# A change to a kernel

A Trainium2 kernel in Tile. Each change is traced through the code before it is run; then its result is given, and at the end why.

## The inputs

From the reference program:

~~~python
D_MODEL = 1024
BATCH = 1
SEQ = 128
DEPTH = 2
DEC_BATCH = 1
DEC_SEQ = 256
PAST_LEN = 128
GRID_W = 64
N_HEADS = 8
N_KV_HEADS = 2
HEAD_DIM = 64
GROUP = N_HEADS // N_KV_HEADS
ATTN_W = N_HEADS * HEAD_DIM
KV_W = N_KV_HEADS * HEAD_DIM
WINDOW = 128
BLOCK = 128
CONV_CH = D_MODEL // 4
CONV_K = 31
FNET_GROUPS = 4
FNET_CH = D_MODEL // 4
FNET_GC = FNET_CH // FNET_GROUPS
N_BRANCH = 3
N_IN = ATTN_W + 2 * KV_W + 2 * CONV_CH + FNET_CH + N_BRANCH * D_MODEL
D_FF = int(math.ceil(8 * D_MODEL / 3 / 128)) * 128
FFN_K = 3
ROPE_THETA = 10000.0
ALPHA = (2 * DEPTH) ** 0.25
BETA = (8 * DEPTH) ** -0.25
NEG_INF = -1e30
LN_EPS = 1e-6
SPLITS = (ATTN_W, ATTN_W + KV_W, ATTN_W + 2 * KV_W, ATTN_W + 2 * KV_W + 2 * CONV_CH,
          ATTN_W + 2 * KV_W + 2 * CONV_CH + FNET_CH)
kernel_name = "hybrid_diffusion_prefix_step"
_drawn_inputs = setup_inputs
def setup_inputs(seed: int = 0) -> dict:
    key = jax.random.key(seed)
    ks = jax.random.split(key, 32)
    def nrm(k, shape, scale):
        return jax.random.normal(k, shape, jnp.float32) * scale
    L = DEPTH
    return {
        "x_prompt": nrm(ks[0], (BATCH, SEQ, D_MODEL), 1.0),
        "x_sample": nrm(ks[1], (DEC_BATCH, DEC_SEQ, D_MODEL), 1.0),
        "cache_k": nrm(ks[2], (DEC_BATCH, DEPTH, PAST_LEN, N_KV_HEADS, HEAD_DIM), 1.0),
        "cache_v": nrm(ks[3], (DEC_BATCH, DEPTH, PAST_LEN, N_KV_HEADS, HEAD_DIM), 1.0),
        "c": nrm(ks[4], (DEC_BATCH, D_MODEL), 1.0),
        "c_ctx": nrm(ks[5], (D_MODEL,), 1.0),
        "w_mod": nrm(ks[6], (L, D_MODEL, 6 * D_MODEL), 0.5 * D_MODEL ** -0.5),
        "b_mod": nrm(ks[7], (L, 6 * D_MODEL), 0.02),
        "w_in": nrm(ks[8], (L, D_MODEL, N_IN), D_MODEL ** -0.5),
        "b_in": nrm(ks[9], (L, N_IN), 0.02),
        "sink": nrm(ks[10], (L, N_HEADS), 0.5),
        "w_attn_o": nrm(ks[11], (L, ATTN_W, D_MODEL), ATTN_W ** -0.5),
        "conv_w": nrm(ks[12], (L, CONV_K, CONV_CH), CONV_K ** -0.5),
        "conv_b": nrm(ks[13], (L, CONV_CH), 0.02),
        "conv_ln_g": 1.0 + nrm(ks[14], (L, CONV_CH), 0.02),
        "conv_ln_b": nrm(ks[15], (L, CONV_CH), 0.02),
        "w_conv_o": nrm(ks[16], (L, CONV_CH, D_MODEL), CONV_CH ** -0.5),
        "w_fnet": nrm(ks[17], (L, FNET_CH, D_MODEL), FNET_CH ** -0.5),
        "b_fnet": nrm(ks[18], (L, D_MODEL), 0.02),
        "w_o": nrm(ks[19], (L, D_MODEL, D_MODEL), BETA * D_MODEL ** -0.5),
        "ln1_g": 1.0 + nrm(ks[20], (L, D_MODEL), 0.02),
        "ln1_b": nrm(ks[21], (L, D_MODEL), 0.02),
        "w_up": nrm(ks[22], (L, D_MODEL, 2 * D_FF), D_MODEL ** -0.5),
        "ffn_conv_w": nrm(ks[23], (L, FFN_K, 2 * D_FF), FFN_K ** -0.5),
        "ffn_conv_b": nrm(ks[24], (L, 2 * D_FF), 0.02),
        "w_down": nrm(ks[25], (L, D_FF, D_MODEL), BETA * D_FF ** -0.5),
        "ln2_g": 1.0 + nrm(ks[26], (L, D_MODEL), 0.02),
        "ln2_b": nrm(ks[27], (L, D_MODEL), 0.02),
    }
def setup_inputs(seed=0):
    import zlib
    import numpy as np
    out = dict(_drawn_inputs(seed))
    spreads = {}
    factors = {'cache_k': 8.0,
     'cache_v': 8.0,
     'b_in': 3.12,
     'sink': 49.464,
     'conv_b': 8.0,
     'conv_ln_g': 51.835,
     'conv_ln_b': 47.172,
     'b_fnet': 36.325,
     'ffn_conv_b': 8.0}
    for name, (base, spread) in spreads.items():
        noise = np.random.default_rng([zlib.crc32(name.encode()), seed]).standard_normal(out[name].shape)
        drawn = base * np.exp(spread * noise) if base else spread * noise
        out[name] = __import__('jax').numpy.asarray(drawn.astype(out[name].dtype))
    for name, factor in factors.items():
        out[name] = (out[name] * factor).astype(out[name].dtype)
    return out
~~~

## The kernel

This version passes the check below. Parts that the changes do not touch are left out, as marked.

~~~python
import math
import numpy as np
import concourse.bass as bass
import concourse.tile as tile
from concourse import mybir
from concourse._compat import with_exitstack
from concourse.masks import make_identity
F32 = mybir.dt.float32
F32R = mybir.dt.float32r
AF = mybir.ActivationFunctionType
ALU = mybir.AluOpType
AX = mybir.AxisListType
P = 128
D = 1024
KD = D // P
DEPTH = 2
LAT = 256
CTX = 128
NTOK = LAT + CTX
GAP = 2
NPAD = NTOK + GAP
NH, NKV, HD = 8, 2, 64
CONV_K = 31
HALF = CONV_K // 2
DFF = 2816
KF = DFF // P
ALPHA = (2 * DEPTH) ** 0.25
EPS = 1e-6
NEG = -1e30
C_Q, C_K, C_CONV, C_F, C_G = 0, 512, 768, 1280, 1536
UP_S = HALF
UP_P = HALF + LAT + HALF
UP_W = UP_P + CTX + HALF
CV_P = LAT + HALF
CV_W = CV_P + CTX
def constants():
    pos = np.arange(LAT)
    row = (pos // 64).astype(np.float32)
    col = (pos % 64).astype(np.float32)
    inv = (np.float32(10000.0) ** (-np.arange(16, dtype=np.float32) / np.float32(16))).astype(np.float32)
    ang = np.concatenate([row[:, None] * inv, col[:, None] * inv], axis=-1).astype(np.float32)
    cos, sin = np.cos(ang.astype(np.float64)), np.sin(ang.astype(np.float64))
    rope = np.stack([cos, sin], 1).reshape(2, P, 2, 32).transpose(1, 0, 2, 3)
    q = np.arange(P)[:, None]
    j = np.arange(P)[None, :]
    mask = np.zeros((P, 2, 384), np.float32)
    mask[:, 0, 128:256] = np.where(j <= q, 0.0, NEG)
    mask[:, 1, 0:128] = np.where(j >= q, 0.0, NEG)
    def dft(n):
        a = 2.0 * np.pi * ((np.arange(n)[:, None] * np.arange(n)[None, :]) % n) / n
        return np.cos(a), np.sin(a)
    c, s = dft(LAT)
    ds = np.concatenate([c[:P, 0::2], s[:P, 0::2], c[:P, 1::2], s[:P, 1::2]], 1) / math.sqrt(LAT * 64)
    c, s = dft(CTX)
    dp = np.concatenate([c, s], 1) / math.sqrt(CTX * 64)
    c, s = dft(64)
    dg = np.concatenate([c, -s])
    f = lambda a: np.ascontiguousarray(a, dtype=np.float32)
    flat = lambda a: a.reshape(P, -1)
    return {"k_att": f(np.concatenate([flat(rope), flat(mask)], 1)),
            "k_dft": f(np.concatenate([flat(ds), dp, dg], 1))}
def f32(ap):
    return ap.bitcast(F32)
class Net:
    BUFS = {"raw": 3, "whi": 5, "wlo": 5, "hT": 2, "r": 18, "s4": 8, "s2": 8, "g": 19, "sm": 28,
            "cv": 2, "col": 2, "kk": 3, "cst": 2, "md": 2}
    def __init__(self, ctx, tc, a):
        self.tc, self.nc, self.a = tc, tc.nc, a
        self.sb = ctx.enter_context(tc.tile_pool(name="sb", bufs=1))
        self.ps = ctx.enter_context(tc.tile_pool(name="ps", bufs=1, space=bass.MemoryType.PSUM))
        self.dr = ctx.enter_context(tc.tile_pool(name="dr", bufs=1, space=bass.MemoryType.DRAM))
        self.n = 0
        self.modcol, self.bmod, self.colsets = {}, {}, {}
        self.gate_sums = []
    def t(self, tag, shape, dtype=F32):
        self.n += 1
        return self.sb.tile(shape, dtype, tag=tag, name=f"{tag}{self.n}", bufs=self.BUFS[tag])
    def const(self, nm, shape):
        return self.sb.tile(shape, F32, tag=nm, name=nm, bufs=1)
    def s4(self):
        return self.t("s4", [P, D])
    def s2(self):
        return self.t("s2", [P, 512])
    def g(self):
        return self.t("g", [P, NPAD])
    def r(self):
        return self.t("r", [P, NPAD], F32R)
    def kk(self):
        return self.t("kk", [P, P])
    def sm(self, w):
        return self.t("sm", [P, 16])[:, :w]
    def psum(self, tag="ps"):
        self.n += 1
        return self.ps.tile([P, 512], F32, tag=tag, name=f"{tag}{self.n}", bufs={"ps": 2, "acc": 6}[tag])
    def load(self, dst, src):
        self.nc.sync.dma_start(dst, src)
    WARM = 30
    def busy(self, n):
        ps = self.psum()
        for i in range(n):
            self.nc.tensor.matmul(ps[:, 0:P], self.zeros, self.zeros, start=i == 0, stop=i == n - 1)
    def setup(self):
        nc, a = self.nc, self.a
# ... lines 104 to 107 left out
        make_identity(nc, self.ident)
        self.mhalf = self.const("mhalf", [P, 1])
        nc.gpsimd.memset(self.mhalf, -0.5)
        self.zero2 = self.const("zero2", [P, 2 * KD])
        nc.gpsimd.memset(self.zero2, 0.0)
        self.cpad = self.const("cpad", [P, KD, 32])
        nc.gpsimd.memset(self.cpad, 0.0)
        ct, ch = self.kk()[0:2 * KD, :], self.kk()[0:2 * KD, :]
        self.load(ct, a["c2"])
        nc.vector.tensor_scalar(ch, ct, 0.5, None, op0=ALU.mult)
        nc.scalar.activation(ct, ch, AF.Tanh)
        nc.vector.scalar_tensor_tensor(ch, ct, 1.0, ch, op0=ALU.add, op1=ALU.mult)
        pt = self.psum()
        nc.tensor.transpose(pt[:, 0:2 * KD], ch, self.ident[0:2 * KD, 0:2 * KD])
        nc.vector.tensor_copy(
            self.cpad[:, :, 0:2], pt[:, 0:2 * KD].rearrange("p (v k) -> p k v", v=2))
        self.cscr = self.dr.tile([2, D], F32, tag="cscr", name="cscr", bufs=1)
        self.silu = ch
        self.gscr = self.dr.tile([DEPTH, 2, 2, D], F32, tag="gscr", name="gscr", bufs=1)
        self.xscr = self.dr.tile([3, P, D], F32, tag="xscr", name="xscr", bufs=1)
    def setup_late(self):
        nc, a = self.nc, self.a
        nc.sync.dma_start(self.cscr.rearrange("v (k p) -> (v k) p", p=P), self.silu)
        att = self.const("att", [P, 128 + 768])
        self.load(att, a["k_att"])
        self.rope = att[:, 0:128].rearrange("p (t s c) -> p t s c", t=2, s=2)
        self.mask = att[:, 128:896].rearrange("p (t k) -> p t k", t=2)
        self.kT = [[self.sb.tile([P, 512], F32R, tag=f"kT{v}{i}", name=f"kT{v}{i}", bufs=1) for i in range(2)]
                   for v in range(NKV)]
        self.upad = [self.const(f"upad{i}", [P, UP_W]) for i in range(2)]
        for u in self.upad:
            nc.gpsimd.memset(u, 0.0)
    def halves(self, parts):
        out = []
        for raw in parts:
            shp = [P, 1024]
            hi, lo = self.t("whi", shp, F32R), self.t("wlo", shp, F32R)
            if len(raw.shape) == 3:
                hi, lo = (x.rearrange("p (k c) -> p k c", k=raw.shape[1]) for x in (hi, lo))
            self.nc.scalar.copy(hi, raw)
            self.nc.vector.tensor_tensor(lo, raw, f32(hi), op=ALU.subtract)
            out.append((hi, lo))
        return out
    def raw(self, w):
        r = self.t("raw", [P, 2048]).rearrange("p (k c) -> p k c", k=w.shape[1])
        self.load(r, w)
        return r
    def col_halves(self, raw):
        w = raw.shape[2] // 2
        return [raw[:, :, 0:w], raw[:, :, w:2 * w]]
    def mm3(self, ps, lh, ll, rh, rl, first, last):
        mm = self.nc.tensor.matmul
        mm(ps, lh, rh, start=first, stop=False)
        mm(ps, lh, rl, start=False, stop=False)
        mm(ps, ll, rh, start=False, stop=last)
    def ws_tile(self, hT, w, n=NTOK):
        ps = self.psum()[:, 0:n]
        for k in range(KD):
            self.mm3(ps, w[0][:, k, :], w[1][:, k, :], hT[0][:, k, 0:n], hT[1][:, k, 0:n], k == 0, k == KD - 1)
        return ps
    MODS = {"A": 0, "B": 1, "G": 2}
    STRIDE = 2
    def mod_products(self, ps, src, ks, n):
        for k in reversed(ks):
            for i in reversed(range(4)):
                self.nc.tensor.matmul(ps[32 * i:32 * i + 32, 0:n], self.cpad[:, k, :], src[k, i],
                                      start=ks[0] == 0 and k == ks[-1], stop=ks[-1] == KD - 1 and k == ks[0])
    def mod_first(self, l, s):
        src = {}
        for u in range(2):
            r = self.t("raw", [P, 2048]).rearrange("p (j k c) -> p j k c", j=2, k=4)
            self.load(r, self.a["w_mod0"][s, u])
            for j in range(2):
                for kk in range(4):
                    for i in range(2):
                        src[4 * u + kk, 2 * j + i] = r[:, j, kk, i * P:i * P + P]
        yield
        ps = self.psum("ps")
        for k in range(KD):
            self.mod_products(ps, src, [k], P)
        self.mod_columns(l, "A", ps, P, 2 * s, "ps")
        yield
    def mod_stream(self, groups):
        steps = [(l, kind, k) for l, kind in groups for k in range(0, KD, self.STRIDE)]
        src = {}
        def fetch(l, kind, k0):
            for k in range(k0, k0 + self.STRIDE):
                w = self.a["w_mod"][l, self.MODS[kind], k].rearrange("p j (i c) -> p (j i) c", c=512)
                for i in range(4):
                    src[k, i] = self.s2()
                    self.load(src[k, i], w[:, i])
        fetch(*steps[0])
        yield
        for n, (l, kind, k0) in enumerate(steps):
            if k0 == 0:
                ps = self.psum("acc")
            self.mod_products(ps, src, range(k0, k0 + self.STRIDE), 512)
            if k0 + self.STRIDE == KD:
# ... lines 206 to 212 left out
    def mod_gates(self, l, ps):
        nc, a, n = self.nc, self.a, 512
        row = self.s2()
        nc.gpsimd.memset(row, 0.0)
        r4 = row.rearrange("(j i r) c -> j i r c", r=32, j=2)
        for v in range(2):
            for j in range(2):
                self.load(r4[j, :, v, :], a["b_g"][l, j].rearrange("(i c) -> i c", c=n))
        nc.vector.tensor_tensor(row, ps, row, op=ALU.add)
        for v in range(2):
            for j in range(2):
                nc.sync.dma_start(self.gscr[l, j, v].rearrange("(i c) -> i c", c=n), r4[j, :, v, :])
# ... lines 225 to 247 left out
        def fetch(i):
            n, k = tiles[i]
            l, kind, j = units[n]
            self.load(w[i % 2], self.a["w_modr"][l, self.MODS[kind], j, k])
# ... lines 252 to 270 left out
    def gate_rows(self, tag):
        nc = self.nc
        for l, j, cols in self.gate_sums:
            pt = self.psum(tag)[0:2 * KD, 0:P]
            nc.tensor.transpose(pt, cols, self.ident)
            row = self.kk()[0:2 * KD, :]
            nc.scalar.copy(row, pt)
            nc.sync.dma_start(self.gscr[l, j].rearrange("v (k p) -> (v k) p", p=P), row)
        self.gate_sums = []
    def paced(self, units, slots):
        steps = self.mod_rows(units) if units else iter(())
        need, done = len(units) * KD + 1, [0, 0]
        def step():
            done[0] += 1
            while done[1] * slots < need * done[0]:
                done[1] += 1
                next(steps, None)
        return step
    def gate_bc(self, l, j):
        out = []
        for v in range(2):
            t = self.s4()
            self.load(t, self.gscr[l, j, v].partition_broadcast(P))
            out.append(t)
        return out
    def bcast(self, src):
        t = self.s4()
        self.load(t, src.partition_broadcast(P))
        return t
    def columns(self, l):
        nc, a = self.nc, self.a
        st = self.s2()
        self.load(st.rearrange("r (j p) -> r j p", j=4), a["par"][l])
        pt = self.psum()
        for j in range(4):
            nc.tensor.transpose(pt[:, j * P:(j + 1) * P], st[:, j * P:(j + 1) * P], self.ident)
        c = self.t("cst", [P, 4, P])
        nc.vector.tensor_copy(c.rearrange("p j r -> p (j r)"), pt)
        half = lambda ap: nc.vector.tensor_scalar(ap, ap, 0.5, None, op0=ALU.mult)
        half(c[:, 0, 2:28])
        half(c[:, 0, 30:34])
# ... lines 312 to 315 left out
        for g in (1, 4):
            nc.vector.tensor_scalar(self.bmod[l][:, g], self.bmod[l][:, g], 1.0, None, op0=ALU.add)
        self.modcol[l] = self.t("md", [P, 4, 2, KD])
        self.colsets[l] = {
            "b_conv": c[:, 0, 0:4], "b_gate": c[:, 0, 4:28], "conv_b": c[:, 0, 28:30],
# ... lines 321 to 323 left out
    def stats(self, src, w):
        nc = self.nc
        n = max(1, w // 512)
        st = self.sm(16)
        s3 = st[:, 0:6 * n].rearrange("p (n s) -> p n s", s=6)
        for i in range(n):
            nc.vector.bn_stats(s3[:, i, :], src[:, i * (w // n):(i + 1) * (w // n)])
        mv = self.sm(16)
        nc.vector.bn_aggr(mv[:, 0:2], s3)
        nc.vector.tensor_scalar(mv[:, 2:3], mv[:, 1:2], EPS, None, op0=ALU.add)
        nc.gpsimd.tensor_tensor(mv[:, 3:4], mv[:, 2:3], self.mhalf, op=ALU.pow)
        return mv[:, 0:1], mv[:, 3:4]
    def norm(self, dst, src, w):
        mu, rstd = self.stats(src, w)
        self.nc.vector.tensor_scalar(dst, src, mu, rstd, op0=ALU.subtract, op1=ALU.mult)
    def norm_act(self, dst, src, total):
        nc = self.nc
        c = self.sm(4)
        nc.vector.tensor_scalar(c[:, 0:1], total, -1.0 / D, None, op0=ALU.mult)
        nc.scalar.activation(dst, src, AF.Square, bias=c[:, 0:1], accum_out=c[:, 1:2])
        nc.vector.tensor_scalar(c[:, 1:2], c[:, 1:2], 1.0 / D, EPS, op0=ALU.mult, op1=ALU.add)
        nc.gpsimd.tensor_tensor(c[:, 2:3], c[:, 1:2], self.mhalf, op=ALU.pow)
        nc.vector.tensor_tensor(c[:, 3:4], c[:, 0:1], c[:, 2:3], op=ALU.mult)
        nc.scalar.activation(dst, src, AF.Identity, bias=c[:, 3:4], scale=c[:, 2:3])
    def to_hT(self, l, which, t, k0, nk, xhat, tag):
        nc = self.nc
        mc = self.modcol[l]
        v = 0 if t == 2 else 1
        p3 = self.psum(tag)[:, 0:nk * P].rearrange("p (k c) -> p k c", k=nk)
        for i in range(nk):
            nc.tensor.transpose(p3[:, i, :], xhat[:, (k0 + i) * P:(k0 + i + 1) * P], self.ident)
        h3 = self.s2()[:, 0:nk * P].rearrange("p (k c) -> p k c", k=nk)
        for i in range(nk):
            k = k0 + i
            sh = mc[:, 2 * which, v, k:k + 1]
            sc = mc[:, 2 * which + 1, v, k:k + 1]
            if nk < 4 and i % 2:
                nc.vector.tensor_scalar(h3[:, i, :], p3[:, i, :], sc, sh, op0=ALU.mult, op1=ALU.add)
            else:
                nc.scalar.activation(h3[:, i, :], p3[:, i, :], AF.Identity, bias=sh, scale=sc)
        return h3
    def split_hT(self, t, k0, nk, h3, hT, gap):
        o = t * P + (gap if t == 2 else 0)
        hs, ls = (x[:, k0:k0 + nk, o:o + P] for x in hT)
        self.nc.scalar.copy(hs, h3)
        self.nc.vector.tensor_tensor(ls, h3, f32(hs), op=ALU.subtract)
    def new_hT(self, gap):
        out = [self.t("hT", [P, KD, NPAD], F32R) for _ in range(2)]
        if gap:
            for h in out:
                self.nc.vector.tensor_copy(h[:, :, LAT:LAT + GAP], self.zero2.rearrange("p (k c) -> p k c", c=2))
        return out
    def b_raw(self, l, half, kq):
        r = self.t("raw", [P, 2048])
        self.load(r.rearrange("p (u c) -> p u c", u=2),
                  self.a["w_z"][l, half, 2 * kq:2 * kq + 2].rearrange("u p k c -> p u (k c)"))
        return r.rearrange("p (k c) -> p k c", k=4)
    def b_mm(self, hT, w, acc, kq, tiles):
        for t in tiles:
            ts = slice(t * P, t * P + P)
            for h in range(2):
                hi, lo = w[h]
                for kk in range(2):
                    k = kq * 4 + h * 2 + kk
                    self.mm3(acc[t], hT[0][:, k, ts], hT[1][:, k, ts], hi[:, kk, :], lo[:, kk, :],
                             k == 0, k == KD - 1)
    def b_split(self, raw):
        return self.halves([raw[:, 0:2, :], raw[:, 2:4, :]])
    def b_bias(self, l):
        bb = self.s4()
        self.load(bb, self.a["b_z"][l].partition_broadcast(P))
        return bb
    def b_out(self, l, half, acc, z, bb):
        nc, a = self.nc, self.a
        o = 0 if half else 512
        for t in range(3):
            nc.vector.tensor_tensor(z[t][:, o:o + 512], acc[t], bb[:, o:o + 512], op=ALU.add)
        if not half:
            nc.sync.dma_start(a["o_k"][l], z[2][:, 512:640])
            nc.sync.dma_start(a["o_v"][l], z[2][:, 640:768])
    def start_first(self, l, xhat, hT, z):
        acc = [[self.psum("acc") for _ in range(3)] for _ in range(2)]
        mods = [self.mod_first(l, s) for s in range(4)]
        def loads(s):
            ws = [self.s4().rearrange("p (k c) -> p k c", k=2) for _ in range(2)]
            for half in range(2):
                self.load(ws[half], self.a["w_z"][l, half, s])
            return ws
        def products(s, raws):
            for half, (hi, lo) in enumerate(self.halves(raws)):
                for t in range(3):
                    ts = slice(t * P, t * P + P)
                    for kk in range(2):
                        k = 2 * s + kk
                        self.mm3(acc[half][t], hT[0][:, k, ts], hT[1][:, k, ts], hi[:, kk, :], lo[:, kk, :],
                                 k == 0, k == KD - 1)
        next(mods[0])
        late = None
        for s in range(4):
            for _ in mods[s]:
                pass
            raws = loads(s)
            if s < 3:
                next(mods[s + 1])
            for t in range(3):
                self.split_hT(t, 2 * s, 2, self.to_hT(l, 0, t, 2 * s, 2, xhat[t], "ps"), hT, 0)
            if late:
                products(*late)
            late = s, raws
        self.setup_late()
        bb = self.b_bias(l)
        products(*late)
        for half in range(2):
            self.b_out(l, half, acc[half], z, bb)
    def start_next(self, l, acc, hT, z):
        bb = self.b_bias(l)
        self.b_out(l, 0, acc, z, bb)
        acc = [self.psum("acc") for _ in range(3)]
        for kq in range(2):
            w = self.b_split(self.b_raw(l, 1, kq))
            self.b_mm(hT, w, acc, kq, range(3))
        self.b_out(l, 1, acc, z, bb)
    def mixing(self, l, first, hT, mods, rows):
        nc, a = self.nc, self.a
        z = [self.s4() for _ in range(3)]
        (self.start_first if l == 0 else self.start_next)(l, first, hT, z)
        cols = self.colsets[l]
        def conv_in():
            gl = []
            for u in range(2):
                for j, w in enumerate(self.halves(self.col_halves(self.raw(a["w_cv"][l, u])))):
                    ps = self.ws_tile(hT, w)
                    gt = self.g()[:, 0:NTOK]
                    bias = cols["b_conv"][:, 2 * u + j:2 * u + j + 1]
                    if u == 0:
                        nc.scalar.activation(gt, ps, AF.Identity, bias=bias)
                    else:
                        nc.scalar.activation(gt, ps, AF.Tanh, bias=bias, scale=0.5)
                    gl.append(gt)
                    yield
            for j in range(2):
                for o, s, n in ((UP_S, 0, LAT), (UP_P, LAT, CTX)):
                    nc.vector.scalar_tensor_tensor(self.upad[j][:, o:o + n], gl[2 + j][:, s:s + n], 1.0,
                                                   gl[j][:, s:s + n], op0=ALU.add, op1=ALU.mult)
        merged, m_hl = [None] * KD, []
        def split(m):
            hi, lo = self.r()[:, 0:NTOK], self.r()[:, 0:NTOK]
            nc.scalar.activation(hi, merged[m], AF.Copy, scale=0.5)
            nc.vector.scalar_tensor_tensor(lo, merged[m], 0.5, f32(hi), op0=ALU.mult, op1=ALU.subtract)
            m_hl.append((hi, lo))
        def branch(br, base, wname, kn, bT, first=None):
            w = a[wname][l]
            wid = 2048 // kn
            mph = wid // 256
            for m0 in range(0, KD, 2):
                c0 = m0 * P
                gw = self.halves(self.col_halves(self.raw(a["w_g"][l, base * 4 + m0 // 2])))
                if c0 % wid == 0:
                    pw = self.halves(self.col_halves(self.raw(w[c0 // wid])))
                for m in (m0, m0 + 1):
                    ps = self.ws_tile(hT, gw[m - m0])
                    gt = self.g()[:, 0:NTOK]
                    i = base * KD + m
                    nc.scalar.activation(gt, ps, AF.Tanh, bias=cols["b_gate"][:, i:i + 1], scale=0.5)
                    if m == 0 and first:
                        first()
                    hi, lo = pw[(m - c0 // wid * (wid // P)) // mph]
                    cs = slice((m % mph) * P, (m % mph) * P + P)
                    ps = self.psum("acc" if br else "ps")[:, 0:NTOK]
                    for k in range(kn):
                        self.mm3(ps, hi[:, k, cs], lo[:, k, cs], bT[k][0], bT[k][1], k == 0, k == kn - 1)
                    if br == 0:
                        y = self.g()[:, 0:NTOK]
# ... lines 497 to 511 left out
        def mod():
            next(mods, None)
        step_rows = self.paced(rows, 10)
        ci = conv_in()
        next(ci)
        cv = self.keys(l, z)
        next(ci)
        aT, cT, fT = [], [], []
        ft = self.fourier([z[t][:, 768:1024] for t in range(3)], fT)
        next(ft)
        next(ci)
        next(ft, None)
        prep, scores, values = self.attention(l, z, cv, aT)
        prep()
        mod()
        for _ in ci:
            pass
        cb = self.conv_branch(l, cT)
        scores(0)
        for i, _ in enumerate(branch(0, 2, "w_f", 2, fT)):
            if i < 7:
                scores(i + 1)
            if i in (1, 3, 5):
                values(i // 2)
            next(cb, None)
            if i % 2:
                mod()
        for i, _ in enumerate(branch(1, 0, "w_a", 4, aT, lambda: values(3))):
            next(cb, None)
            if i >= 4:
                step_rows()
            if i % 2:
                mod()
        for i, _ in enumerate(branch(2, 1, "w_c", 2, cT, lambda: [None for _ in cb])):
            step_rows()
            if i % 2:
                mod()
        for _ in mods:
# ... lines 550 to 552 left out
    def fourier(self, f, out):
        nc, a = self.nc, self.a
        ds, dp, eo = self.s2(), self.s2(), self.s2()
        self.load(ds, a["k_dft"][:, 0:512])
        self.load(dp[:, 0:320], a["k_dft"][:, 512:832])
        nc.vector.tensor_tensor(eo[:, 0:256], f[0], f[1], op=ALU.add)
        nc.vector.tensor_tensor(eo[:, 256:512], f[0], f[1], op=ALU.subtract)
        units = [(j, par) for j in range(2) for par in range(2)]
        pps = [self.psum("acc") for _ in units]
        for (j, par), pp in zip(units, pps):
            o = 64 * (2 * j + par)
            for i in range(3):
                for h in range(2):
                    if i < 2:
                        lhs, rhs = eo[:, i * 256 + o:i * 256 + o + 64], ds[:, (2 * i + h) * P:(2 * i + h + 1) * P]
                    else:
                        lhs, rhs = f[2][:, o:o + 64], dp[:, h * P:h * P + P]
                    nc.tensor.matmul(pp[64 * h:64 * h + 64, i * P:i * P + P], lhs, rhs, start=True, stop=True)
        abs_ = []
        for pp in pps:
            ab = self.g()
            nc.scalar.copy(ab[:, 0:LAT].rearrange("p (c e) -> p e c", e=2),
                           pp[:, 0:LAT].rearrange("p (e c) -> p e c", e=2))
            nc.scalar.copy(ab[:, LAT:NTOK], pp[:, LAT:NTOK])
            abs_.append(ab)
        yield
        pys = [self.psum("acc")[:, 0:NTOK] for _ in range(2)]
        for (j, par), ab in zip(units, abs_):
            nc.tensor.matmul(pys[j][64 * par:64 * par + 64, :], dp[:, 256:320], ab[:, 0:NTOK], start=True, stop=True)
        out.extend(self.split_r(py) for py in pys)
    def split_r(self, src):
        hi, lo = self.r()[:, 0:NTOK], self.r()[:, 0:NTOK]
        self.nc.scalar.copy(hi, src)
        self.nc.vector.tensor_tensor(lo, src, f32(hi), op=ALU.subtract)
        return hi, lo
    def rotate(self, dst, src, t, n):
        nc = self.nc
        cos = self.rope[:, t, 0, :].unsqueeze(1).to_broadcast([P, n, 32])
        sin = self.rope[:, t, 1, :].unsqueeze(1).to_broadcast([P, n, 32])
        tmp = self.s2()[:, 0:n * 64].rearrange("p (h b c) -> p h b c", h=n, b=2)
        for b in range(2):
            nc.vector.tensor_tensor(dst[:, :, b, :], src[:, :, b, :], cos, op=ALU.mult)
            nc.gpsimd.tensor_tensor(tmp[:, :, b, :], src[:, :, 1 - b, :], sin, op=ALU.mult)
        nc.vector.tensor_tensor(dst[:, :, 0, :], dst[:, :, 0, :], tmp[:, :, 0, :], op=ALU.subtract)
        nc.vector.tensor_tensor(dst[:, :, 1, :], dst[:, :, 1, :], tmp[:, :, 1, :], op=ALU.add)
    def keys(self, l, z):
        nc, a = self.nc, self.a
        ckv = self.t("col", [P, 2 * P])
        self.load(ckv, a["cache"][l])
        ck, cv = ckv[:, 0:P], ckv[:, P:2 * P]
        ks = []
        for t in range(2):
            kr = self.g()[:, 0:P]
            self.rotate(kr.rearrange("p (h b c) -> p h b c", h=2, b=2),
                        z[t][:, 512:640].rearrange("p (h b c) -> p h b c", h=2, b=2), t, 2)
            ks.append(kr)
        ks += [ck, z[2][:, 512:640]]
        pt = self.psum("acc")
        for i, k in enumerate(ks):
            nc.tensor.transpose(pt[:, i * P:(i + 1) * P], k, self.ident)
        for v in range(NKV):
            src = pt[HD * v:HD * v + HD, :]
            hi, lo = self.kT[v]
            nc.scalar.copy(hi[0:HD, :], src)
            nc.vector.tensor_tensor(lo[0:HD, :], src, f32(hi)[0:HD, :], op=ALU.subtract)
            nc.scalar.copy(hi[HD:P, :], f32(hi)[0:HD, :])
            nc.scalar.copy(lo[HD:P, :], f32(lo)[0:HD, :])
        return cv
    def attention(self, l, z, cv, out):
        nc, a = self.nc, self.a
        sink = self.sm(NH)
        qT, prob = [], {}
        vs = [z[0][:, 640:768], z[1][:, 640:768], cv, z[2][:, 640:768]]
        def prep():
            self.load(sink, a["sink"][l].partition_broadcast(P))
            qr = []
            for t in range(2):
                q = self.s2()
                v4 = lambda x: x.rearrange("p (h b c) -> p h b c", h=NH, b=2)
                self.rotate(v4(q), v4(z[t][:, 0:512]), t, NH)
                qr.append(q)
            qr.append(z[2][:, 0:512])
            for j in range(4):
                pt = self.psum("acc")
                for t in range(3):
                    nc.tensor.transpose(pt[:, t * P:(t + 1) * P], qr[t][:, j * P:(j + 1) * P], self.ident)
                for par in range(2):
                    src = pt[HD * par:HD * par + HD, 0:NTOK]
                    q = self.r()[:, 0:NTOK]
                    nc.scalar.activation(q[0:HD, :], src, AF.Copy, scale=HD ** -0.5)
                    nc.vector.scalar_tensor_tensor(q[HD:P, :], src, HD ** -0.5, f32(q)[0:HD, :],
                                                   op0=ALU.mult, op1=ALU.subtract)
                    qT.append(q)
        def scores(h):
            kh, kl = self.kT[h // 4]
            q = qT[h]
            mx = self.sm(16)
            m3, n3, s3, e3, i3 = (mx[:, 3 * i:3 * i + 3] for i in range(5))
            pss = []
            for t in range(3):
                ks = slice(0, 384) if t < 2 else slice(256, 512)
                n = ks.stop - ks.start
                ps = self.psum("acc")[:, 0:n]
                qt = q[:, t * P:(t + 1) * P]
                nc.tensor.matmul(ps, qt, kh[:, ks], start=True, stop=False)
                nc.tensor.matmul(ps, qt, kl[:, ks], start=False, stop=True)
                if t < 2:
                    sc = self.g()[:, 0:n]
                    nc.vector.tensor_tensor_reduce(sc, ps, self.mask[:, t, :], 1.0, sink[:, h:h + 1],
                                                   ALU.add, ALU.max, m3[:, t:t + 1])
                    pss.append((sc, sc))
                else:
                    ps = ps[:, P:2 * P]
                    nc.vector.reduce_max(m3[:, 2:3], ps, axis=AX.X)
                    pss.append((self.kk(), ps))
            nc.vector.tensor_scalar(n3, m3, sink[:, h:h + 1], -1.0, op0=ALU.max, op1=ALU.mult)
            for t, (dst, src) in enumerate(pss):
                nc.scalar.activation(dst, src, AF.Exp, bias=n3[:, t:t + 1], accum_out=s3[:, t:t + 1])
            nc.scalar.activation(e3, n3, AF.Exp, bias=sink[:, h:h + 1])
            nc.vector.tensor_tensor(s3, s3, e3, op=ALU.add)
            nc.vector.reciprocal(i3, s3)
            for t, (dst, _) in enumerate(pss):
                nc.scalar.activation(dst, dst, AF.Copy, scale=i3[:, t:t + 1])
            prob[h] = [d for d, _ in pss]
        def values(j):
            pT = []
            for par in range(2):
                pr = prob.pop(2 * j + par)
                pts = [self.psum("acc"), self.psum("acc")]
                for i in range(3):
                    dst = pts[i // 2][:, (i % 2) * 256:(i % 2) * 256 + 256]
                    for t in range(2):
                        nc.tensor.transpose(dst[:, t * P:(t + 1) * P], pr[t][:, i * P:(i + 1) * P], self.ident)
                nc.tensor.transpose(pts[1][:, 256:384], pr[2], self.ident)
                p = self.s4()
# ... lines 688 to 702 left out
    def conv_branch(self, l, out):
        nc, cols = self.nc, self.colsets[l]
        acc = [self.t("cv", [P, CV_W]) for _ in range(2)]
# ... lines 706 to 729 left out
        for j in range(2):
# ... lines 731 to 735 left out
            out.append(self.split_r(y))
    def close(self, acc, x, gate, lg, lb, last=None):
        nc = self.nc
        r = self.s4()
        for n in range(2):
            cs = slice(n * 512, n * 512 + 512)
            nc.vector.tensor_tensor(r[:, cs], acc[n], gate[:, cs], op=ALU.mult)
            nc.vector.scalar_tensor_tensor(r[:, cs], x[:, cs], ALPHA, r[:, cs], op0=ALU.mult, op1=ALU.add)
        mu, rstd = self.stats(r, D)
        nc.vector.scalar_tensor_tensor(r, r, mu, lg, op0=ALU.subtract, op1=ALU.mult)
        if last is not None:
            for n, eng in enumerate((nc.sync, nc.scalar)):
                cs = slice(n * 512, n * 512 + 512)
                nc.vector.scalar_tensor_tensor(r[:, cs], r[:, cs], rstd, lb[:, cs], op0=ALU.mult, op1=ALU.add)
                eng.dma_start(last[:, cs], r[:, cs])
            return None, None
        total = self.sm(1)
        nc.vector.scalar_tensor_tensor(r, r, rstd, lb, op0=ALU.mult, op1=ALU.add, accum_out=total)
        return r, total
    def x_mm(self, acc, k, nk, lhs, w, tiles, off, ns=(0, 1)):
        hi, lo = w
        for t in tiles:
            ts = slice(off[t], off[t] + P)
            for n in ns:
                cs = slice(n * 512, n * 512 + 512)
                self.mm3(acc[t][n], lhs[0][:, ts], lhs[1][:, ts], hi[:, cs], lo[:, cs], k == 0, k == nk - 1)
    def row_halves(self, raw):
        return self.halves([raw[:, 0, :], raw[:, 1, :]])
    TAIL = 5
    NF = 4
    def layer(self, l, first, hT, mods, mix_rows, rows):
# ... lines 767 to 770 left out
        acc = [[self.psum("acc"), self.psum("acc")] for _ in range(3)]
# ... lines 772 to 780 left out
        def tail(t, n):
            for k, w in tail_w:
                self.x_mm(tail_acc, k, KD, m_hl[k], w, [t], off, [n])
# ... lines 784 to 790 left out
        raws = []
# ... lines 792 to 795 left out
        for t in range(3):
            xa = self.s4()
            self.load(xa, self.x_src(l, t))
            xt, total = self.close(acc[t], xa, gate[0 if t == 2 else 1], lg, lb)
            x1.append(xt)
            xh = self.s4()
            self.norm_act(xh, xt, total)
            if t == 0:
                tail(2, 0)
            hf = [self.to_hT(l, 1, t, 4 * q, 4, xh, "acc") for q in range(2)]
            h2f.append(hf)
            if t == 0:
                tail(2, 1)
            o = t * P + (GAP if t == 2 else 0)
            for (u, v), r in raws:
                for h in range(2):
                    i = 2 * u + h + v * KF
                    if i not in pre:
                        pre[i] = self.psum("ps" if len(pre) < 2 else "acc")[:, 0:NPAD]
                        nc.vector.memset(pre[i][:, LAT:LAT + GAP], 0.0)
                    for k in range(KD):
                        nc.tensor.matmul(pre[i][:, o:o + P], r[:, k, h * P:h * P + P], hf[k // 4][:, k % 4, :],
                                         start=k == 0, stop=k == KD - 1)
        for t in range(3):
            for q in range(2):
                self.split_hT(t, 4 * q, 4, h2f[t][q], h2, GAP)
        step_rows = self.paced(rows, 17 if len(rows) > 1 else 9)
        gT = {}
        off2 = (0, P, 2 * P + GAP)
        held = []
        acc = []
        def down(u):
            if not acc:
                acc.extend([self.psum("acc"), self.psum("acc")] for _ in range(3))
            for h, w in enumerate(self.row_halves(self.raw(a["w_d"][l, u]))):
                k = 2 * u + h
                if k < KF - self.TAIL:
                    self.x_mm(acc, k, KF, gT[k], w, range(3), off2)
                else:
                    held.append((k, w))
        def up_tile(i, w):
            ps = pre[i] if i in pre else self.ws_tile(h2, w, NPAD)
            w = [cols[f"ffn_w{s}"][:, i:i + 1] for s in range(3)]
            c = self.g()
            nc.scalar.activation(c, ps, AF.Identity, bias=cols["ffn_b"][:, i:i + 1], scale=w[1])
            nc.vector.scalar_tensor_tensor(c[:, 1:NPAD], ps[:, 0:NPAD - 1], w[0], c[:, 1:NPAD],
                                           op0=ALU.mult, op1=ALU.add)
            nc.vector.scalar_tensor_tensor(c[:, 0:NPAD - 1], ps[:, 1:NPAD], w[2], c[:, 0:NPAD - 1],
                                           op0=ALU.mult, op1=ALU.add)
            return c
        for u in range(KF // 2):
            ws = []
            for v in range(2):
                if 2 * u + v * KF in pre:
                    ws.append([None, None])
                else:
                    ws.append(self.halves(self.col_halves(self.raw(a["w_u"][l, u, v]))))
            for h in range(2):
                i = 2 * u + h
                cg = up_tile(i, ws[0][h])
                th = self.g()
                nc.scalar.activation(th, cg, AF.Tanh)
                nc.vector.scalar_tensor_tensor(cg, th, 1.0, cg, op0=ALU.add, op1=ALU.mult)
                cv = up_tile(KF + i, ws[1][h])
                nc.vector.tensor_tensor(cg, cg, cv, op=ALU.mult)
                hi, lo = self.r(), self.r()
                nc.scalar.copy(hi, cg)
                nc.vector.tensor_tensor(lo, cg, f32(hi), op=ALU.subtract)
                gT[i] = (hi, lo)
                if u >= 1:
                    step_rows()
            if u >= 1:
                down(u - 1)
            if u == 7 or u == KF // 2 - 1:
                self.gate_rows("ps")
        down(KF // 2 - 1)
        gate = self.gate_bc(l, 1)
        lg, lb = self.bcast(a["ln"][l, 2]), self.bcast(a["ln"][l, 3])
        last = l == DEPTH - 1
        def tail_mm(t, n):
            for k, w in held:
                self.x_mm(acc, k, KF, gT[k], w, [t], off2, [n])
        for t in range(2):
            for n in range(2):
                tail_mm(t, n)
        hT = zacc = None
        if not last:
            hT = self.new_hT(0)
            raws = [self.b_raw(l + 1, 0, kq) for kq in range(2)]
            zacc, hfs = [], []
        for t in range(3):
            dst = (a["o_xp"] if t == 2 else a["o_xs"][t * P:(t + 1) * P, :]) if last else None
            x2, total = self.close(acc[t], x1[t], gate[0 if t == 2 else 1], lg, lb, dst)
            if not last:
                nc.sync.dma_start(self.xscr[t], x2)
                xh = self.s4()
                self.norm_act(xh, x2, total)
            if t == 0:
                tail_mm(2, 0)
            if not last:
                hf = [self.to_hT(l + 1, 0, t, 4 * q, 4, xh, "ps") for q in range(2)]
                hfs.append(hf)
            if t == 0:
                tail_mm(2, 1)
            if not last:
                zacc.append(self.psum("acc"))
                for k in range(KD):
                    nc.tensor.matmul(zacc[t], hf[k // 4][:, k % 4, :], raws[k // 4][:, k % 4, :],
                                     start=k == 0, stop=k == KD - 1)
        if not last:
            for t in range(3):
                for q in range(2):
                    self.split_hT(t, 4 * q, 4, hfs[t][q], hT, 0)
        return zacc, hT
    def x_src(self, l, t):
        a = self.a
        if l:
            return self.xscr[t]
        return a["x_p"] if t == 2 else a["x_s"][t * P:(t + 1) * P]
    def run(self):
        self.setup()
        xhat = [self.s4() for _ in range(3)]
        for t in range(3):
            self.load(xhat[t], self.x_src(0, t))
        self.columns(0)
        for x in xhat:
            self.norm(x, x, D)
        mods = [[(0, "B")], []]
        mix_rows = [[(0, "G", 0)], [(1, "G", 0)]]
        ffn_rows = [[(0, "G", 1), (1, "A", 0), (1, "A", 1), (1, "B", 0), (1, "B", 1)], [(1, "G", 1)]]
        first, hT = xhat, self.new_hT(0)
        for l in range(DEPTH):
            first, hT = self.layer(l, first, hT, mods[l], mix_rows[l], ffn_rows[l])
@with_exitstack
def body(ctx, tc, **a):
    Net(ctx, tc, a).run()
_OUTS = {"o_xp": (CTX, D), "o_xs": (LAT, D), "o_k": (DEPTH, CTX, P), "o_v": (DEPTH, CTX, P)}
def layout(i):
    a = {n: np.asarray(v) for n, v in i.items()}
    cat = np.concatenate
    w_in, L = a["w_in"], DEPTH
    def cols(w, width=256):
        r, c = w.shape[1:]
        return w.reshape(L, r // P, P, c // width, width).transpose(0, 3, 2, 1, 4)
    def rows(w, n=2):
        r, c = w.shape[1:]
        return w.reshape(L, r // (n * P), n, P, c).transpose(0, 1, 3, 2, 4)
    rt = lambda v: v.reshape(L, -1, P)
    def padded(*parts):
        x = cat(parts, 1)
        return cat([x, np.zeros((L, P - x.shape[1], P), x.dtype)], 1)
# ... lines 947 to 975 left out
def kernel(**inputs):
# ... lines 977 to 980 left out
    args = {n: nc.dram_tensor(n, v.shape, mybir.dt.from_np(v.dtype), kind="ExternalInput").ap()
            for n, v in arrays.items()}
    for n, s in _OUTS.items():
        args[n] = nc.dram_tensor(n, s, F32, kind="ExternalOutput").ap()
    with tile.TileContext(nc) as tc:
        body(tc, **args)
    r = run_bass_kernel_spmd(nc, [arrays], core_ids=[0]).results[0]
    return (r["o_xp"].reshape(1, CTX, D), r["o_xs"].reshape(1, LAT, D),
            r["o_k"].reshape(1, DEPTH, CTX, NKV, HD), r["o_v"].reshape(1, DEPTH, CTX, NKV, HD))
~~~

## The check

Each version is built for the chip and then run in the instruction-level simulator with its race detector on. The run must end, and the outputs must be finite and agree with the reference within bounds. A version can fail by a data race, a semaphore race, a deadlock, NaN or inf, wrong values, a read of memory that it has not written, or a refusal by the build. The simulator fills memory that was never written with NaN and refuses most reads of bytes that still belong to an earlier tile. Tile gives a tile its slot at its first write; tiles of one tag take their slots in the order in which the code first writes them, while other ready work may be reordered; a deadlock over slots is found when the kernel is built.

## Change 1, to the kernel above

~~~diff
--- before.py
+++ after.py
@@ -62,7 +62,7 @@
 def f32(ap):
     return ap.bitcast(F32)
 class Net:
-    BUFS = {"raw": 3, "whi": 5, "wlo": 5, "hT": 2, "r": 18, "s4": 8, "s2": 8, "g": 19, "sm": 28,
+    BUFS = {"raw": 3, "whi": 6, "wlo": 5, "hT": 2, "r": 18, "s4": 8, "s2": 8, "g": 19, "sm": 28,
             "cv": 2, "col": 2, "kk": 3, "cst": 2, "md": 2}
     def __init__(self, ctx, tc, a):
         self.tc, self.nc, self.a = tc, tc.nc, a
~~~

### Trace

1. The diff has one hunk, in `BUFS`: `"whi": 5` becomes `"whi": 6`. It touches the SBUF tag `whi` only. No PSUM tag, semaphore, index or operand changes.

2. Users of the tag. `halves` sets `shp = [P, 1024]` and calls `self.t("whi", shp, F32R), self.t("wlo", shp, F32R)`. The slot is 1024 × 4 = 4096 B per partition, so `whi` goes from 20480 to 24576 B. `wlo` stays at five slots.

3. Could the uneven counts harm order? Each pair is written by `self.nc.scalar.copy(hi, raw)` and then by the subtraction into `lo`. On the sixth pair, `hi` may take slot 6 without waiting for pair 1, while `lo` still waits for `wlo` slot 1 to be released. First writes keep code order within each tag. One more slot only removes a wait on `hi`; releases of `lo` still come from the products of pair 1, which depend on nothing in pair 6. No new cycle follows.

4. Does the space still hold? All tags lie in one pool `sb` with per-tag `bufs`, open for the whole kernel, so every tag's slots add. Per partition, unpadded, before the change:
   - `raw` 3 × 8192 = 24576
   - `whi` and `wlo` 10 × 4096 = 40960 (sum 65536)
   - `hT` 2 × 8 × 386 × 4 = 24704 (90240)
   - `r` 18 × 1544 = 27792 (118032)
   - `s4` 8 × 4096 = 32768 (150800)
   - `s2` 8 × 2048 = 16384 (167184)
   - `g` 19 × 1544 = 29336 (196520)
   - `sm` 28 × 64 = 1792 (198312)
   - `cv` 2 × 399 × 4 = 3192 (201504)
   - `col` 2 × 1024 = 2048 (203552)
   - `kk` 3 × 512 = 1536 (205088)
   - `cst` 2 × 2048 = 4096 (209184)
   - `md` 2 × 256 = 512 (209696)

5. Constants whose shapes are printed: `mhalf` 4, `zero2` 2 × 8 × 4 = 64, `cpad` 8 × 32 × 4 = 1024, `att` 896 × 4 = 3584, four `kT` tiles of 512 × 4 = 8192, two `upad` tiles of 429 × 4 = 3432. These make 16300. The sum is 225996 B. The allocations of `ident` and `zeros` fall in unprinted lines of `setup`; both are used as operands at least 128 wide, so they can only add. `ident` as a full fp32 square would be 512 B more.

6. What is the limit? The Trainium skill's SBUF page gives 224 KiB active per partition on trn2, which is 229376 B, and about 208 KiB (212992 B) once DMA scratch is taken out. The passing code already needs 225996 B, above 212992, so the 208 KiB figure cannot be the one enforced here. The ceiling that remains is the physical 229376 B. Before the change the spare room is at most 229376 − 225996 = 3380 B.

7. After the change the counted total is 225996 + 4096 = 230092 B, which is 716 B past 229376. This omits `ident`, `zeros` and all padding. Rounding 1544 to 1568 over the 37 slots of `r` and `g` adds 888 B; `cv`, `upad` and `mhalf` add about 60 more. With `ident` and `zeros` at 512 B each the total is near 232064 B, about 2.6 KiB over.

8. Could some counted tag never be allocated, or be smaller than counted? `hT` reaches its width in `new_hT`, which `run` calls. `raw` is written at 2048 columns by `b_raw`. `cst` and `md` are made in `columns`, called from `run`. `kT`, `att` and `upad` come from `setup_late`, called by `start_first` at `l == 0`. `cv` is created in `conv_branch`. `col` is written in `keys` at 256 columns. `g` and `r` are asked for at `NPAD` by their helpers. Every size stands.

9. Can slots of different tags overlap in time to save room? The pool is entered once in `__init__` through `ctx.enter_context`, and nothing printed closes it. Slots belong to their tag, so `setup`-only space is not handed to `whi`.

10. Weighing: ordering and values are untouched by the extra slot. The space sum passes the physical partition size even with the lowest estimate of the unseen constants, so the allocation cannot be placed. The forecast is that the build refuses the kernel for lack of SBUF space, before any instruction runs.

Verdict before the run: the build refuses it (chance of passing: 4 in 100).

### Result

The version was refused by the build.

~~~text
ValueError: Not enough space for pool "sb" with 226.625 kb per partition, max_allocated=0 in MemoryType.SB. There was 222.8740234375 kb per partition left
  Pool allocated at kernel.py:69
  line 986, in kernel: body(tc, **args)
~~~

## Trying a fix

Step 7 found this: `"whi": 6` makes pool "sb" 226.625 kb, its 232064 B, against 222.874 left, 3.751 kb too much. Cutting `wlo` to four frees 4 kb; `held` keeps five pairs at `TAIL = 5`, so `TAIL` is lowered to 4 with it.

~~~diff
--- before.py
+++ after.py
@@ -63,5 +63,5 @@
     return ap.bitcast(F32)
 class Net:
-    BUFS = {"raw": 3, "whi": 6, "wlo": 5, "hT": 2, "r": 18, "s4": 8, "s2": 8, "g": 19, "sm": 28,
+    BUFS = {"raw": 3, "whi": 6, "wlo": 4, "hT": 2, "r": 18, "s4": 8, "s2": 8, "g": 19, "sm": 28,
             "cv": 2, "col": 2, "kk": 3, "cst": 2, "md": 2}
     def __init__(self, ctx, tc, a):
@@ -762,5 +762,5 @@
     def row_halves(self, raw):
         return self.halves([raw[:, 0, :], raw[:, 1, :]])
-    TAIL = 5
+    TAIL = 4
     NF = 4
     def layer(self, l, first, hT, mods, mix_rows, rows):
~~~

The pool returns to 222.625 kb, under 222.874. The new risk is a deadlock on `wlo`. `branch` holds two `gw` and two `pw` pairs; `ws` holds four while `held` is still empty; `held` then ends at four, pairs 18 to 21. Each peak equals four slots. The left-out lines that fill `tail_w` likely follow `TAIL` too, which is the main doubt. Chance of passing: 86 in 100.

The patched version passed the check.

The run confirms that the space now suffices and that four `wlo` slots with `TAIL = 4` build without a deadlock; the patched version was not run on a chip. It cures the fault for the check and keeps `"whi": 6`. It gives up one `wlo` slot, so fewer `lo` tiles can be written ahead, and one held pair of late products. That `tail_w` follows `TAIL` was a guess at left-out lines. Neither hunk was tested alone, so the run does not show that `TAIL` had to become 4. The 222.874 kb left is the message's figure; step 7 compared its total with 229376 B.

## Why change 1 failed

The deciding rule is that the summed slots of all tags in pool `sb`, which is opened once in `__init__`, must fit the space that the build has left. It comes from the build's message; the Trainium skill's SBUF page puts the usable space lower, at about 208 KiB. Before the change the pool asked for 227968 B and fitted with 255 B over, and that margin alone protected these lines.

On a chip. The build refuses this version, so no program exists and nothing reaches a chip.

The trace in hindsight. The forecast was right. Step 7 decided it: the extra 4096 B put even the incomplete sum over, and its estimate "near 232064 B" equals the message's figure exactly.

Step 6 is false where it says "The ceiling that remains is the physical 229376 B": the message leaves 228223 B. The overshoot is therefore 3841 B, not step 7's "about 2.6 KiB over". The spare room before the change was 255 B, within step 6's upper bound of 3380 B. The sums 209696, 16300, 225996 and 230092 recount correctly.

Step 5 and the end of step 7 rest on the left-out allocations of `ident` and `zeros`; the matching total makes 512 B each likely. The same match bears out step 9's reading that tags do not share space, and so does the patched version, which fits once `wlo` gives back 4096 B.

To carry over. When a change raises a tag's slot count or slot size in a nearly full SBUF pool, add up all tags with 32-byte rounding and compare with the space that the build actually leaves, which here lay below the physical 224 KiB and above the skill's 208 KiB.
